# A change to a kernel

A Trainium2 kernel in raw Bass for eight cores. Each change is traced through the code before it is run; then its result is given, and at the end why.

## The inputs

From the reference program:

~~~python
D_MODEL = 1024
BATCH = 8
SEQ = 2048
DEPTH = 2
HEAD_DIM = 64
POOL_GROUPS = 4
POOL_WINDOWS = (2, 4, 8, 16)
POOL_GROUP_DIM = 128
POOL_WIDTH = POOL_GROUPS * POOL_GROUP_DIM
DIFF_HEADS = 4
DIFF_QK = DIFF_HEADS * 2 * HEAD_DIM
DIFF_V_DIM = 2 * HEAD_DIM
DIFF_V = DIFF_HEADS * DIFF_V_DIM
FOX_HEADS = 8
FOX_QK = FOX_HEADS * HEAD_DIM
FOX_V = FOX_HEADS * HEAD_DIM
N_BRANCH = 3
BRANCH_WIDTH = 512
ROT_DIM = HEAD_DIM // 4
ROPE_THETA = 500000.0
Q_BLOCK = 128
PLE_DIM = 256
N_GROUPS = 4
EXPERTS_PER_GROUP = 4
N_EXPERTS = N_GROUPS * EXPERTS_PER_GROUP
TOP_K = 2
D_EXPERT = 256
RMS_EPS = 1e-6
IN_SPLITS = (POOL_WIDTH, DIFF_QK, DIFF_QK, DIFF_V, FOX_QK, FOX_QK, FOX_V, FOX_HEADS, N_BRANCH * D_MODEL)
IN_WIDTH = sum(IN_SPLITS)
def setup_inputs(seed: int = 0) -> dict:
    key = jax.random.key(seed)
    ks = jax.random.split(key, 32)
    f32 = jnp.float32
    L, D = DEPTH, D_MODEL
    def nrm(k, shape, scale):
        return jax.random.normal(k, shape, f32) * scale
    def gain(k, shape):
        return 1.0 + 0.05 * jax.random.normal(k, shape, f32)
    return {
        "x": nrm(ks[0], (BATCH, SEQ, D), 1.0),
        "p": nrm(ks[1], (L, BATCH, SEQ, PLE_DIM), 1.0),
        "positions": jnp.broadcast_to(jnp.arange(SEQ, dtype=jnp.int32), (BATCH, SEQ)),
        "attn_norm_g": gain(ks[2], (L, D)),
        "w_in": nrm(ks[3], (L, D, IN_WIDTH), D ** -0.5),
        "pool_w": nrm(ks[4], (L, POOL_GROUPS, POOL_GROUP_DIM, POOL_GROUP_DIM), POOL_GROUP_DIM ** -0.5),
        "pool_scale": gain(ks[5], (L, POOL_WIDTH)),
        "diff_qn_g": gain(ks[6], (L, HEAD_DIM)),
        "diff_kn_g": gain(ks[7], (L, HEAD_DIM)),
        "diff_lambda": nrm(ks[8], (L, 4, HEAD_DIM), 0.1),
        "diff_subln_g": gain(ks[9], (L, DIFF_V_DIM)),
        "fox_qn_g": gain(ks[10], (L, HEAD_DIM)),
        "fox_kn_g": gain(ks[11], (L, HEAD_DIM)),
        "fox_forget_b": 2.0 + 0.1 * jax.random.normal(ks[12], (L, FOX_HEADS), f32),
        "w_branch": nrm(ks[13], (L, N_BRANCH, BRANCH_WIDTH, D), BRANCH_WIDTH ** -0.5),
        "w_out": nrm(ks[14], (L, D, D), D ** -0.5),
        "ffn_norm_g": gain(ks[15], (L, D)),
        "w_route_group": nrm(ks[16], (L, D, N_GROUPS), D ** -0.5),
        "b_route_group": nrm(ks[17], (L, N_GROUPS), 0.01),
        "w_route_expert": nrm(ks[18], (L, D, N_EXPERTS), D ** -0.5),
        "b_route_expert": nrm(ks[19], (L, N_EXPERTS), 0.01),
        "moe_w_gate": nrm(ks[20], (L, N_EXPERTS, D, D_EXPERT), D ** -0.5),
        "moe_w_up": nrm(ks[21], (L, N_EXPERTS, D, D_EXPERT), D ** -0.5),
        "moe_w_down": nrm(ks[22], (L, N_EXPERTS, D_EXPERT, D), D_EXPERT ** -0.5),
        "ple_norm_g": gain(ks[23], (L, D)),
        "w_ple_gate": nrm(ks[24], (L, D, D), D ** -0.5),
        "w_ple": nrm(ks[25], (L, PLE_DIM, D), PLE_DIM ** -0.5),
    }
~~~

## The kernel

This version passes the check below. Parts that the changes do not touch are left out, as marked.

~~~python
import contextlib
import math
import numpy as np
import concourse.bass as bass
import concourse.mybir as mybir
from concourse.bass_utils import run_bass_kernel_spmd
# ... lines 7 to 12 stand in the diff
S = 2048
D = 1024
NT = 16
NQ = 4
# ... lines 17 to 22 stand in the diff
        self.sem, self.name, self.table, self.n = sem, name, table, 0
    def up(self, *key):
        return self.add(1, key)
    def dma(self, *key):
        return self.add(16, key)
    def add(self, by, key):
# ... lines 29 to 31 left out
    def at(self, *key):
        return self.sem, self.table.get((self.name,) + key, 1) if self.table.get("counting") else self.table[(self.name,) + key]
# ... lines 34 to 40 left out
def emit(nc, NL, layer0, table):
    def din(name, shape, dt=F32):
        return nc.dram_tensor(name, list(shape), dt, kind="ExternalInput").ap()
# ... lines 44 to 59 left out
    ffn_g_d = din("ffn_norm_g", [NL, D])
    wrg_d = din("w_route_group", [NL, D, 4])
# ... lines 62 to 74 stand in the diff
        es.enter_context(nc.allow_non_contiguous_dma(reason="tiny per-layer parameter vectors"))
        def sb(name, shape, dt):
            return es.enter_context(nc.sbuf_tensor(name, list(shape), dt))
        def sig(name):
            return Sig(es.enter_context(nc.semaphore(name)), name, table)
        x_sb = sb("x_sb", [128, NT, D], F32)
        hT = sb("hT", [128, 8, S], BF16)
        wsl = [sb("wsl%d" % i, [128, 4096], BF16) for i in range(2)]
        yT = sb("yT", [128, 12, S], BF16)
        R16 = sb("R16", [128, 8192], BF16)
        PR = sb("PR", [128, 8, 512], BF16)
        TFa = sb("TFa", [128, 4, 512], F32)
        TF = [TFa[:, i, :] for i in range(4)]
        TB = [sb("TB%d" % i, [128, 1024], BF16) for i in range(2)]
        g_bc = TFa[:, 0:2, :].rearrange("p a c -> p (a c)")
        ident_f = sb("ident_f", [128, 128], F32)
        ones_f = sb("ones_f", [128, 128], F32)
        tri_f = sb("tri_f", [128, 128], F32)
        sel_last = sb("sel_last", [128, 128], F32)
        ident_b = sb("ident_b", [128, 128], BF16)
# ... lines 95 to 103 left out
        Gc = sb("Gc", [128, NT, 8], F32)
        Gend = sb("Gend", [128, NT, 8], F32)
# ... lines 106 to 112 stand in the diff
        ic16 = sb("ic16", [128, 4, 16], F32)
        lamt = TFa[:, 3, 0:256]
# ... lines 115 to 118 left out
        TB1f = TB[1][:].bitcast(F32)
        LG = TB1f[:, 0:64].rearrange("p (t c) -> p t c", c=4)
        RP = TB1f[:, 64:128].rearrange("p (t c) -> p t c", c=4)
        RS = TB1f[:, 128:256].rearrange("p (a t) -> p a t", a=8)
        LE = TFa[:, 2, 0:256].rearrange("p (t c) -> p t c", c=16)
# ... lines 124 to 130 stand in the diff
        sn = sb("sn", [128, 48], F32)
        PSa = es.enter_context(nc.psum_tensor("PSa", [128, 8, 512], F32))
        pb = [PSa[:, i, :] for i in range(8)]
        def pbb(i):
            return pb[i].bitcast(BF16)
        R16f = R16[:].bitcast(F32)
# ... lines 137 to 143 left out
        U = [R16f[:, i * 528:(i + 1) * 528] for i in range(3)]
        DB = R16[:, 4096:4608]
        QK = R16[:, 0:4096].rearrange("p (a s) -> p a s", a=2)
        Vu = R16[:, 4096:8192].rearrange("p (t c) -> p t c", t=NT)
# ... lines 148 to 158 stand in the diff
        def tsl(t):
            return slice(t * 128, (t + 1) * 128)
        def qsl(q):
            return slice(q * 512, (q + 1) * 512)
        const_pool, const_dve, rope_dve, rope_act, pos_pe = sig("const_pool"), sig("const_dve"), sig("rope_dve"), sig("rope_act"), sig("pos_pe")
        x_load = [sig("x_load%d" % i) for i in range(4)]
        x_store = [sig("x_store%d" % i) for i in range(4)]
        pos_load, gain_load, qkg_load, ffb_load = sig("pos_load"), sig("gain_load"), [sig("qkg_load%d" % i) for i in range(2)], sig("ffb_load")
# ... lines 167 to 173 stand in the diff
        fz_mm, z_dve, z_act, zsum_mm, G_dve, Gsel_mm = (sig(n) for n in ("fz_mm", "z_dve", "z_act", "zsum_mm", "G_dve", "Gsel_mm"))
        pu_mm, pu_halo, pu_act, pu_sum, pu_diff, pw_mm, pw_act = (sig(n) for n in ("pu_mm", "pu_halo", "pu_act", "pu_sum", "pu_diff", "pw_mm", "pw_act"))
        qkv_mm, qk_sq, qk_sum, qk_rs, qk_norm, qk_gain, qk_cast, qk_rot, qk_tp, qk_copy, v_copy, bias_dve = (
            sig(n) for n in ("qkv_mm", "qk_sq", "qk_sum", "qk_rs", "qk_norm", "qk_gain", "qk_cast", "qk_rot", "qk_tp", "qk_copy", "v_copy", "bias_dve"))
# ... lines 178 to 186 stand in the diff
        LAST = {q: 2 * (q + 1) * (q + 2) - 1 for q in range(NQ)}
        def br_no(half, dc, n, q):
            return ((half * 4 + dc) * 3 + n) * 4 + q
        slot_order = []
        slot_end = []
        for li_ in range(NL):
            slot_order.append(("pool", li_))
            slot_end.append((pu_mm, (li_, 15)))
            for u_ in UNITS:
                slot_order.append(("unit", li_, u_))
                slot_end.append((qkv_mm, (li_, u_, 3)))
# ... lines 198 to 206 stand in the diff
        slot_no = {k: i for i, k in enumerate(slot_order)}
        def slot_free(e, *use):
            n = slot_no[use]
            if n >= 2:
                s, key = slot_end[n - 2]
                e.wait_ge(*s.at(*key))
        def w_view(use, a, n):
            return wsl[slot_no[use] % 2][:, 0:n].rearrange("p (k c) -> p k c", k=a)
        def x_final(e, li, n, t):
            if n == 0 and li == 0:
                e.wait_ge(*x_load[t // 4].at())
            elif n == 0:
                e.wait_ge(*x_ple.at(li - 1, t, 1))
# ... lines 220 to 226 stand in the diff
            e.dma_start(out=g_bc, in_=norm_g[n][li].partition_broadcast(128)).then_inc(*gain_load.dma(li, n))
        def norm_act(e, li, n):
# ... lines 229 to 240 left out
        def norm_dve(e, li, n):
            for t in range(NT):
                e.wait_ge(*sq_done.at(li, n, t))
                e.tensor_reduce(sn[:, t:t + 1], TB[t % 2][:], AX.X, ALU.add).then_inc(*sum_done.up(li, n, t))
            e.wait_ge(*root_done.at(li, n))
            e.reciprocal(sn[:, 32:48], sn[:, 16:32]).then_inc(*rinv_done.up(li, n))
# ... lines 247 to 252 stand in the diff
        def norm_pe(e, li, n):
            for t in range(NT):
# ... lines 255 to 262 stand in the diff
            for i, (qg, kg) in enumerate(((dqg_d, dkg_d), (fqg_d, fkg_d))):
                e.dma_start(out=qkg[i][:, 0:64], in_=qg[li].partition_broadcast(128)).then_inc(*qkg_load[i].dma(li, 0))
                e.dma_start(out=qkg[i][:, 64:128], in_=qg[li].partition_broadcast(128)).then_inc(*qkg_load[i].dma(li, 1))
                e.dma_start(out=qkg[i][:, 128:192], in_=kg[li].partition_broadcast(128)).then_inc(*qkg_load[i].dma(li, 2))
# ... lines 267 to 345 left out
        def pooling_pe(e, li):
            use = ("pool", li)
            wv = w_view(use, 8, 4096)
            e.wait_ge(*wsl_load[slot_no[use] % 2].at(use))
            e.wait_ge(*poolw_load.at(li))
            for it in range(16):
# ... lines 352 to 354 left out
                for k in range(8):
                    ins = e.matmul(pb[4 + it % 2], wv[:, k, g * 128:(g + 1) * 128], hT[:, k, qsl(q)], start=(k == 0), stop=(k == 7))
                ins.then_inc(*pu_mm.up(li, it))
                e.wait_ge(*pu_diff.at(li, it))
                if it:
                    e.wait_ge(*pw_act.at(li, it - 1))
# ... lines 361 to 366 stand in the diff
                if it:
                    e.wait_ge(*pu_diff.at(li, it - 1))
                    e.wait_ge(*pu_halo.at(li, it - 1, 1))
                e.copy(U[0][:, 16:528], pb[4 + it % 2]).then_inc(*pu_act.up(li, it))
                e.wait_ge(*pw_mm.at(li, it))
                e.activation(yT[:, g, qsl(q)], pb[6], AF.Copy, scale=pools[:, g:g + 1]).then_inc(*pw_act.up(li, it))
        def pooling_dve(e, li):
# ... lines 374 to 378 left out
            for it in range(16):
# ... lines 380 to 383 left out
                src, sh = U[0], 1
                for step in range(g + 1):
# ... lines 386 to 388 left out
                    src, sh = dst, 2 * sh
# ... lines 390 to 398 left out
        def unit_pool(e, li, u):
# ... lines 400 to 403 left out
            wv = w_view(use, 8, 3072)
            sem = wsl_load[slot_no[use] % 2]
            slot_free(e, *use)
# ... lines 407 to 412 stand in the diff
            return PR[:, 0:2, :].rearrange("p a c -> p (a c)"), PRf[:, 1024:2048], PRf[:, 512:1024], 48
# ... lines 414 to 416 left out
        def proj_mm(e, li, u, tg):
            wv = w_view(("unit", li, u), 8, 3072)
# ... lines 419 to 747 left out
        def branch_dve(e, li):
            for half in range(2):
# ... lines 750 to 769 left out
                for t in range(NT):
                    for cg in range(2):
                        e.wait_ge(*out_mm.at(li, half, t, cg))
                        e.tensor_tensor(x_sb[:, t, cg * 512:(cg + 1) * 512], x_sb[:, t, cg * 512:(cg + 1) * 512], pb[4 + (2 * t + cg) % 4], ALU.add).then_inc(*x_out.up(li, half, t, cg))
# ... lines 774 to 783 stand in the diff
            e.dma_start(out=b_r[:, 0:4], in_=brg_d[li].partition_broadcast(128)).then_inc(*br_load.dma(li, 0))
            e.dma_start(out=b_r[:, 4:20], in_=bre_d[li].partition_broadcast(128)).then_inc(*br_load.dma(li))
        def route_pe(e, li):
            e.wait_ge(*wr_load.at(li))
            e.wait_ge(*hT_done.at(li, 1, NT - 1))
            for t in range(NT):
# ... lines 790 to 800 stand in the diff
            e.wait_ge(*r_dve.at(li, "de"))
            e.activation(RA, RA, AF.Exp).then_inc(*r_act.up(li, 1))
        def route_dve(e, li):
            def bc4(ap):
                return ap.unsqueeze(2).to_broadcast([128, NT, 4])
# ... lines 806 to 810 left out
            e.tensor_tensor(LG, pl[:, :, 0:4], b_r[:, 0:4].unsqueeze(1).to_broadcast([128, NT, 4]), ALU.add).then_inc(*r_dve.up(li, "lg"))
            e.tensor_tensor(LE, pl[:, :, 4:20], b_r[:, 4:20].unsqueeze(1).to_broadcast([128, NT, 16]), ALU.add).then_inc(*r_dve.up(li, "le"))
            e.wait_ge(*r_dve.at(li, "le"))
            e.tensor_reduce(gmax, LG, AX.X, ALU.max).then_inc(*r_dve.up(li, "gmax"))
# ... lines 815 to 824 stand in the diff
            e.wait_ge(*r_dve.at(li, "lsel"))
            e.tensor_reduce(m1, LE, AX.X, ALU.max).then_inc(*r_dve.up(li, "m1"))
            e.wait_ge(*r_dve.at(li, "m1"))
# ... lines 828 to 831 left out
            e.tensor_reduce(m2, RB, AX.X, ALU.max).then_inc(*r_dve.up(li, "m2"))
# ... lines 833 to 838 left out
            e.tensor_reduce(wsum, RA, AX.X, ALU.add).then_inc(*r_dve.up(li, "wsum"))
            e.wait_ge(*r_dve.at(li, "wsum"))
            e.tensor_tensor(coef, wsum, gsum, ALU.mult).then_inc(*r_dve.up(li, "den"))
            e.wait_ge(*r_dve.at(li, "den"))
# ... lines 843 to 939 stand in the diff
                if t >= 2:
                    e.wait_ge(*pt_act.at(li, t - 2))
                for k in range(2):
                    ins = e.transpose(pbb(2 + t % 2)[:, k * 128:(k + 1) * 128], PB[:, t, k * 128:(k + 1) * 128], ident_b[:])
# ... lines 944 to 947 left out
            for cg in range(2):
                use = ("ple", li, cg)
                wv = w_view(use, 8, 4096)
                e.wait_ge(*wsl_load[slot_no[use] % 2].at(use))
                for t in range(NT):
# ... lines 953 to 956 left out
                    for k in range(8):
                        ins = e.matmul(pb[ba], hT[:, k, tsl(t)], wv[:, k, :], start=(k == 0), stop=(k == 7))
# ... lines 959 to 984 left out
        def const_of_pool(e):
# ... lines 986 to 992 left out
            e.affine_select(sel_last[:], ones_f[:], [[0, 128]], ALU.is_equal, 0.0, base=-127, channel_multiplier=1).then_inc(*const_pool.up(1))
# ... lines 994 to 999 stand in the diff
            e.wait_ge(*const_pool.at(2))
            for g in range(4):
# ... lines 1002 to 1007 stand in the diff
            e.tensor_copy(post[:], pb[0][:, 0:NT]).then_inc(*rope_dve.up("post"))
# ... lines 1009 to 1070 left out
        def _(e):
            const_of_dve(e)
            for li in range(NL):
# ... lines 1074 to 1078 left out
                    unit_dve(e, li, u)
                branch_dve(e, li)
# ... lines 1081 to 1086 stand in the diff
        def _(e):
            const_of_pool(e)
            for li in range(NL):
                params_pool(e, li)
                pooling_pool(e, li)
                for u in UNITS:
                    unit_pool(e, li, u)
# ... lines 1094 to 1099 stand in the diff
        def _(e):
# ... lines 1101 to 1111 stand in the diff
                e.dma_start(out=ov[:, 4 * i:4 * i + 4, :], in_=x_sb[:, 4 * i:4 * i + 4, :]).then_inc(*x_store[i].dma())
            for i in range(4):
# ... lines 1114 to 1120 stand in the diff
    key = (NL, layer0)
    if key not in _CACHE:
        _CACHE[key] = build_program(NL, layer0)
    return _CACHE[key]
def _run(xin, inputs, layers):
    NL = len(layers)
    l0 = layers[0]
    nc = _prog(NL, l0)
    shared = {}
    for n in W_NAMES:
        a = np.asarray(inputs[n], dtype=np.float32)[l0:l0 + NL]
# ... lines 1132 to 1137 stand in the diff
    for b in range(8):
        m = dict(shared)
# ... lines 1140 to 1152 left out
~~~

## The check

Each version is built for the chip and then run in the instruction-level simulator with its race detector on. The run must end, and the outputs must be finite and agree with the reference within bounds. A version can fail by a data race, a semaphore race, a deadlock, NaN or inf, wrong values, a read of memory that it has not written, or a refusal by the build. The simulator fills memory that was never written with NaN and refuses most reads of bytes that still belong to an earlier tile.

## Change 1, to the kernel above

~~~diff
--- before.py
+++ after.py
@@ -7,6 +7,7 @@
 F32 = mybir.dt.float32
 BF16 = mybir.dt.bfloat16
 I32 = mybir.dt.int32
+U32 = mybir.dt.uint32
 AF = mybir.ActivationFunctionType
 ALU = mybir.AluOpType
 AX = mybir.AxisListType
@@ -17,6 +18,8 @@
 INW = 6664
 EPS = 1e-6
 BIG = 30000.0
+NJ = 7
+HC = 1032
 O_POOL, O_DQ, O_DK, O_DV, O_FQ, O_FK, O_FV, O_FZ, O_GZ = 0, 512, 1024, 1536, 2048, 2560, 3072, 3584, 3592
 class Sig:
     def __init__(self, sem, name, table):
@@ -62,13 +65,16 @@
     brg_d = din("b_route_group", [NL, 4])
     wre_d = din("w_route_expert", [NL, D, 16])
     bre_d = din("b_route_expert", [NL, 16])
-    mg_d = din("moe_w_gate", [NL, 16, D, 256])
-    mu_d = din("moe_w_up", [NL, 16, D, 256])
-    md_d = din("moe_w_down", [NL, 16, 256, D])
+    wgu_d = din("moe_w_gu", [NL, 2048, 4096])
+    wdn_d = din("moe_w_dn", [NL, 2048, 2048])
     ple_g_d = din("ple_norm_g", [NL, D])
     wpg_d = din("w_ple_gate", [NL, D, D])
     wp_d = din("w_ple", [NL, 256, D])
     out_d = nc.dram_tensor("out", [S, D], F32, kind="ExternalOutput").ap()
+    wgu_s = [nc.dram_tensor("wgu_s%d" % i, [2048, 4096], BF16).ap() for i in range(NL)]
+    wdn_s = [nc.dram_tensor("wdn_s%d" % i, [2048, 2048], BF16).ap() for i in range(NL)]
+    h_s = nc.dram_tensor("h_s", [NJ * 512, HC], BF16).ap()
+    y_s = nc.dram_tensor("y_s", [NJ * 512, D], F32).ap()
     norm_g = (attn_g_d, ffn_g_d, ple_g_d)
     es = contextlib.ExitStack()
     with es:
@@ -106,7 +112,7 @@
         zz2 = TFa[:, 2, 0:128]
         zz = zz2.rearrange("p (t c) -> p t c", c=8)
         carry = TFa[:, 2, 128:256].rearrange("p (t c) -> p t c", c=8)
-        biasu = sb("biasu", [128, 2, NT, NT], F32)
+        biasu = sb("biasu", [128, 2, NT, 8], F32)
         wfz = sb("wfz", [128, 8, 8], BF16)
         poolw = sb("poolw", [128, 4, 128], BF16)
         pools = sb("pools", [128, 4], F32)
@@ -124,7 +130,19 @@
         RA = TFa[:, 2, 256:512].rearrange("p (t c) -> p t c", c=16)
         RB = TFa[:, 3, 0:256].rearrange("p (t c) -> p t c", c=16)
         comb = TFa[:, 3, 256:512].rearrange("p (t c) -> p t c", c=16)
-        gmax, gsum, m1, m2, wsum, coef = (RS[:, i, :] for i in range(6))
+        OH = TB1f[:, 256:320].rearrange("p (t c) -> p t c", c=4)
+        PX = [TB1f[:, 320 + 96 * i:416 + 96 * i].rearrange("p (t c) -> p t c", c=4) for i in range(2)]
+        kc = sb("kc", [128, 48], F32)
+        tie_w, thr, tile_row, wbase = kc[:, 0:4], kc[:, 4:8], kc[:, 8:15], kc[:, 16:20]
+        lower = kc[:, 20:36].rearrange("p (a b) -> p a b", a=4)
+        rt = sb("rt", [128, 64], F32)
+        rt44 = rt[:, 0:16].rearrange("p (a b) -> p a b", a=4)
+        ntile, gbase, gend = rt[:, 16:20], rt[:, 20:24], rt[:, 24:28]
+        rt73 = rt[:, 28:49].rearrange("p (a b) -> p a b", a=NJ)
+        tgrp, rpos = rt[:, 49:56], sb("rpos", [128, NT], F32)
+        pos_u = sb("pos_u", [128, NT], U32)
+        widx = sb("widx", [128, NJ, 4], U32)
+        gmax, gsum, m1, m2, wsum, coef, rmx = (RS[:, i, :] for i in range(7))
         halo = sb("halo", [128, 16], F32)
         post = sb("post", [128, NT], F32)
         invf = sb("invf", [128, 8], F32)
@@ -148,11 +166,20 @@
         M4 = R16[:].rearrange("p (c s) -> p c s", c=4)
         PRf = PR[:].rearrange("p a c -> p (a c)").bitcast(F32)
         WO = PR[:].rearrange("p a c -> p (a c)").rearrange("p (c d) -> p c d", c=4)
-        combT = R16f[0:16, 0:2048]
-        selE = R16f[0:16, 2048:4096].rearrange("p (e m) -> p e m", e=16)
         yTf = yT[:].rearrange("p a s -> p (a s)")
-        ACT4 = yTf[:, 0:16384].rearrange("p (c s) -> p c s", c=8)
-        WD = yTf[:, 16384:24576].rearrange("p (e f d) -> p e f d", e=4, f=2)
+        yTff = yTf.bitcast(F32)
+        hrow = yTf[:, 0:NT * HC].rearrange("p (t c) -> p t c", c=HC)
+        hcomb = yTff[:, 0:NT * HC // 2].rearrange("p (t c) -> p t c", c=HC // 2)[:, :, 512:516]
+        hTs = [yTf[:, 4096 * i:4096 * (i + 1)].rearrange("p (k s) -> p k s", k=8) for i in range(2)]
+        ACT4 = [yTf[:, 8192 + 4096 * i:8192 + 4096 * (i + 1)].rearrange("p (c s) -> p c s", c=8) for i in range(2)]
+        hs = yTf[:, 16512:16512 + 4 * HC].rearrange("p (t c) -> p t c", c=HC)
+        hs_comb = yTff[:, 8256:8256 + 2 * HC].rearrange("p (t c) -> p t c", c=HC // 2)[:, :, 512:516]
+        combT = yTff[0:4, 10320:10832]
+        YS = [PRf[:, 0:1024], PRf[:, 1024:2048], yTff[:, 10832:11856]]
+        yg = [yTff[:, 1024 * i:1024 * (i + 1)] for i in range(8)]
+        hTf = hT[:].rearrange("p k s -> p (k s)")
+        GU = [w[:].rearrange("p (k c) -> p k c", k=8) for w in wsl] + [hTf[:, 4096 * i:4096 * (i + 1)].rearrange("p (k c) -> p k c", k=8) for i in range(4)]
+        WD = [R16[:, 2048 * i:2048 * (i + 1)].rearrange("p (f d) -> p f d", f=2) for i in range(4)]
         PB = R16[:, 0:4096].rearrange("p (t c) -> p t c", t=NT)
         PT = R16[:, 4096:8192].rearrange("p (k s) -> p k s", k=2)
         WP = PR[:].rearrange("p a c -> p (a c)")[:, 0:2048].rearrange("p (k d) -> p k d", k=2)
@@ -167,7 +194,10 @@
         lam_load, subg_load, pools_load = sig("lam_load"), sig("subg_load"), sig("pools_load")
         poolw_load, wfz_load = sig("poolw_load"), sig("wfz_load")
         wsl_load = [sig("wsl_load%d" % i) for i in range(2)]
-        wo_load, wr_load, br_load, wd_load = sig("wo_load"), sig("wr_load"), sig("br_load"), [sig("wd_load%d" % i) for i in range(4)]
+        wo_load, wr_load, br_load = sig("wo_load"), sig("wr_load"), sig("br_load")
+        gu_load, wd_load = [sig("gu_load%d" % i) for i in range(6)], [sig("wd_load%d" % i) for i in range(4)]
+        conv, zero_store, h_scat, hs_load = sig("conv"), sig("zero_store"), sig("h_scat"), sig("hs_load")
+        y_store, yg_load = [sig("y_store%d" % i) for i in range(3)], [sig("yg_load%d" % i) for i in range(8)]
         pe_in_load, wp_load = sig("pe_in_load"), sig("wp_load")
         sq_done, sum_done, root_done, rinv_done, hn_done, htp_done, hT_done = (sig(n) for n in ("sq_done", "sum_done", "root_done", "rinv_done", "hn_done", "htp_done", "hT_done"))
         lam_dve, lam_act = sig("lam_dve"), sig("lam_act")
@@ -178,9 +208,10 @@
         s_mm, e_act, mask_dve, av_mm = sig("s_mm"), sig("e_act"), sig("mask_dve"), sig("av_mm")
         l_act, o_dve, d_dve, d_sq, d_mm, d_act, y_dve = (sig(n) for n in ("l_act", "o_dve", "d_dve", "d_sq", "d_mm", "d_act", "y_dve"))
         gate_mm, br_mm, gate_act, br_dve, out_mm, x_out = (sig(n) for n in ("gate_mm", "br_mm", "gate_act", "br_dve", "out_mm", "x_out"))
-        r_mm, r_dve, r_act, ct_mm, ct_dve, sel_pool = (sig(n) for n in ("r_mm", "r_dve", "r_act", "ct_mm", "ct_dve", "sel_pool"))
-        cb_mm, cb_act, eg_mm, eu_mm, eg_act, eu_dve, ea_dve, ed_mm, x_moe = (
-            sig(n) for n in ("cb_mm", "cb_act", "eg_mm", "eu_mm", "eg_act", "eu_dve", "ea_dve", "ed_mm", "x_moe"))
+        r_mm, r_dve, r_act, rank_mm = (sig(n) for n in ("r_mm", "r_dve", "r_act", "rank_mm"))
+        cb_mm, cb_act, eg_mm, eu_mm, eg_act, eu_dve, ea_dve, ed_mm, y_ev, x_moe = (
+            sig(n) for n in ("cb_mm", "cb_act", "eg_mm", "eu_mm", "eg_act", "eu_dve", "ea_dve", "ed_mm", "y_ev", "x_moe"))
+        hs_tp, hs_copy, ct_mm, ct_act = sig("hs_tp"), sig("hs_copy"), sig("ct_mm"), sig("ct_act")
         pt_mm, pt_act, lg_mm, lp_mm, lg_act, lp_dve, x_ple = (sig(n) for n in ("pt_mm", "pt_act", "lg_mm", "lp_mm", "lg_act", "lp_dve", "x_ple"))
         UNITS = range(8)
         STEPS = [(q, kb) for q in range(NQ) for kb in range(4 * (q + 1))]
@@ -198,9 +229,6 @@
             for b_ in range(24):
                 slot_order.append(("branch", li_, b_))
                 slot_end.append((br_mm, (li_, 4 * b_ + 3)))
-            for ex_ in range(16):
-                slot_order.append(("expert", li_, ex_))
-                slot_end.append((eu_mm, (li_, ex_, 3, 1)))
             for cg_ in range(2):
                 slot_order.append(("ple", li_, cg_))
                 slot_end.append((lg_mm, (li_, cg_, 15)))
@@ -220,7 +248,7 @@
             elif n == 1:
                 e.wait_ge(*x_out.at(li, 1, t, 1))
             else:
-                e.wait_ge(*x_moe.at(li, 3, t, 1))
+                e.wait_ge(*x_moe.at(li, t))
         def norm_sp(e, li, n):
             if n or li:
                 x_final(e, li, n, NT - 1)
@@ -247,6 +275,9 @@
             e.wait_ge(*rinv_done.at(li, n))
             e.wait_ge(*gain_load.at(li, n))
             for t in range(NT):
+                if n == 1:
+                    e.scalar_tensor_tensor(hrow[:, t, 0:D], x_sb[:, t, :], sn[:, 32 + t:33 + t], g_bc, ALU.mult, ALU.mult).then_inc(*hn_done.up(li, n, t))
+                    continue
                 if t >= 2:
                     e.wait_ge(*htp_done.at(li, n, t - 2))
                 e.scalar_tensor_tensor(TB[t % 2][:], x_sb[:, t, :], sn[:, 32 + t:33 + t], g_bc, ALU.mult, ALU.mult).then_inc(*hn_done.up(li, n, t))
@@ -255,8 +286,9 @@
                 e.wait_ge(*hn_done.at(li, n, t))
                 if t >= 2:
                     e.wait_ge(*hT_done.at(li, n, t - 2))
+                src = hrow[:, t, :] if n == 1 else TB[t % 2]
                 for k in range(8):
-                    ins = e.transpose(pbb(t % 2)[:, k * 128:(k + 1) * 128], TB[t % 2][:, k * 128:(k + 1) * 128], ident_b[:])
+                    ins = e.transpose(pbb(t % 2)[:, k * 128:(k + 1) * 128], src[:, k * 128:(k + 1) * 128], ident_b[:])
                 ins.then_inc(*htp_done.up(li, n, t))
         def params_sp(e, li):
             e.wait_ge(*rinv_done.at(li, 0))
@@ -361,6 +393,8 @@
                 e.matmul(pb[6], poolw[:, g, :], DB[:, 0:512], start=True, stop=True).then_inc(*pw_mm.up(li, it))
         def pooling_act(e, li):
             e.wait_ge(*pools_load.at(li))
+            if li == 0:
+                e.wait_ge(*zero_store.at())
             for it in range(16):
                 g, q = divmod(it, NQ)
                 e.wait_ge(*pu_mm.at(li, it))
@@ -407,6 +441,9 @@
             e.dma_start(out=wv[:, :, 0:128], in_=w_in_v[:, :, oq + j * 128:oq + (j + 1) * 128]).then_inc(*sem.dma(use, 0))
             e.dma_start(out=wv[:, :, 128:256], in_=w_in_v[:, :, ok + j * 128:ok + (j + 1) * 128]).then_inc(*sem.dma(use, 1))
             e.dma_start(out=wv[:, :, 256:384], in_=w_in_v[:, :, ov + j * 128:ov + (j + 1) * 128]).then_inc(*sem.dma(use))
+            rows = slice(256 * u, 256 * (u + 1))
+            e.dma_start(out=wgu_s[li][rows], in_=wgu_d[li, rows]).then_inc(*conv.dma(li, u, 0))
+            e.dma_start(out=wdn_s[li][rows], in_=wdn_d[li, rows]).then_inc(*conv.dma(li, u, 1))
         def qk_scratch(tg):
             if tg % 2 == 0:
                 return TFa[:, 0, :].bitcast(BF16), TFa[:, 2:4, :].rearrange("p a c -> p (a c)"), TFa[:, 1, :], 0
@@ -774,10 +811,6 @@
         def route_pool(e, li):
             e.dma_start(out=w_r[:, :, 0:4], in_=wrg_d[li].rearrange("(k p) c -> p k c", p=128)).then_inc(*wr_load.dma(li, 0))
             e.dma_start(out=w_r[:, :, 4:20], in_=wre_d[li].rearrange("(k p) c -> p k c", p=128)).then_inc(*wr_load.dma(li))
-            e.wait_ge(*out_mm.at(li, 1, NT - 1, 1))
-            e.memset(R16f[0:16, 2048:4096], 1.0).then_inc(*sel_pool.up(li, 0))
-            e.wait_ge(*sel_pool.at(li, 0))
-            e.affine_select(R16f[0:16, 2048:4096], R16f[0:16, 2048:4096], [[-1, 16], [0, 128]], ALU.is_equal, 0.0, base=0, channel_multiplier=1).then_inc(*sel_pool.up(li, 1))
         def route_sp(e, li):
             if li:
                 e.wait_ge(*rinv_done.at(li, 1))
@@ -790,11 +823,9 @@
                 for k in range(8):
                     ins = e.matmul(pb[0][:, t * 20:(t + 1) * 20], hT[:, k, tsl(t)], w_r[:, k, :], start=(k == 0), stop=(k == 7))
             ins.then_inc(*r_mm.up(li))
-            e.wait_ge(*r_dve.at(li, "comb"))
-            for t in range(NT):
-                ins = e.transpose(pb[1 + t // 4][0:16, (t % 4) * 128:(t % 4 + 1) * 128], comb[:, t, :], ident_f[:])
-                if t % 4 == 3:
-                    ins.then_inc(*ct_mm.up(li, t // 4))
+            e.wait_ge(*r_dve.at(li, "onehot"))
+            e.matmul(pb[1][:, 0:64], tri_f[:], OH.rearrange("p t c -> p (t c)"), start=True, stop=True)
+            e.matmul(pb[1][:, 64:128], ones_f[:], OH.rearrange("p t c -> p (t c)"), start=True, stop=True).then_inc(*rank_mm.up(li))
         def route_act(e, li):
             e.wait_ge(*r_dve.at(li, "dg"))
             e.activation(RA[:, :, 0:4], RA[:, :, 0:4], AF.Exp).then_inc(*r_act.up(li, 0))
@@ -815,10 +846,18 @@
             e.wait_ge(*r_dve.at(li, "gmax"))
             e.tensor_tensor(RA[:, :, 0:4], LG, bc4(gmax), ALU.subtract).then_inc(*r_dve.up(li, "dg"))
             e.tensor_tensor(RP, LG, bc4(gmax), ALU.is_ge).then_inc(*r_dve.up(li, "gsel"))
+            e.memset(TB1f[:, 320:512], 0.0).then_inc(*r_dve.up(li, "pad"))
+            e.wait_ge(*r_dve.at(li, "gsel"))
+            e.tensor_tensor(OH, RP, tie_w.unsqueeze(1).to_broadcast([128, NT, 4]), ALU.mult).then_inc(*r_dve.up(li, "tie"))
+            e.wait_ge(*r_dve.at(li, "tie"))
+            e.tensor_reduce(rmx, OH, AX.X, ALU.max).then_inc(*r_dve.up(li, "first"))
+            e.wait_ge(*r_dve.at(li, "first"))
+            e.tensor_tensor(OH, OH, bc4(rmx), ALU.is_equal).then_inc(*r_dve.up(li, "onehot"))
             e.wait_ge(*r_act.at(li, 0))
             e.tensor_reduce(gsum, RA[:, :, 0:4], AX.X, ALU.add).then_inc(*r_dve.up(li, "gsum"))
             e.wait_ge(*r_dve.at(li, "gsum"))
-            e.tensor_scalar(RP, RP, 1.0, BIG, ALU.subtract, ALU.mult).then_inc(*r_dve.up(li, "gbias"))
+            e.wait_ge(*r_dve.at(li, "onehot"))
+            e.tensor_scalar(RP, OH, 1.0, BIG, ALU.subtract, ALU.mult).then_inc(*r_dve.up(li, "gbias"))
             e.wait_ge(*r_dve.at(li, "gbias"))
             e.tensor_tensor(LE.rearrange("p t (g x) -> p (t g) x", g=4), LE.rearrange("p t (g x) -> p (t g) x", g=4),
                             RP.rearrange("p t g -> p (t g)").unsqueeze(2).to_broadcast([128, NT * 4, 4]), ALU.add).then_inc(*r_dve.up(li, "lsel"))
@@ -843,97 +882,175 @@
             e.reciprocal(coef, coef).then_inc(*r_dve.up(li, "coef"))
             e.wait_ge(*r_dve.at(li, "coef"))
             e.tensor_tensor(comb, RA, bc16(coef), ALU.mult).then_inc(*r_dve.up(li, "comb"))
+            e.wait_ge(*r_dve.at(li, "comb"))
+            e.tensor_reduce(hcomb, comb.rearrange("p t (g x) -> p t x g", g=4), AX.X, ALU.add).then_inc(*r_dve.up(li, "hcomb"))
+            rank = pb[1][:, 0:64].rearrange("p (t c) -> p t c", c=4)
+            total = pb[1][:, 64:128].rearrange("p (t c) -> p t c", c=4)
+            e.wait_ge(*rank_mm.at(li))
+            e.tensor_copy(PX[0][:, 8:24, :], total).then_inc(*r_dve.up(li, "scan", 0))
             for i in range(4):
-                e.wait_ge(*ct_mm.at(li, i))
-                e.tensor_copy(combT[:, qsl(i)], pb[1 + i][0:16, :]).then_inc(*ct_dve.up(li, i))
+                e.wait_ge(*r_dve.at(li, "scan", i))
+                e.tensor_tensor(PX[1 - i % 2][:, 8:24, :], PX[i % 2][:, 8:24, :], PX[i % 2][:, 8 - 2 ** i:24 - 2 ** i, :], ALU.add).then_inc(*r_dve.up(li, "scan", i + 1))
+            e.wait_ge(*r_dve.at(li, "scan", 4))
+            upto = PX[0][:, 8:24, :]
+            e.tensor_tensor(rt44, PX[0][:, 23, :].unsqueeze(2).to_broadcast([128, 4, 4]), thr.unsqueeze(1).to_broadcast([128, 4, 4]), ALU.is_gt).then_inc(*r_dve.up(li, "full"))
+            e.wait_ge(*r_dve.at(li, "full"))
+            e.tensor_reduce(ntile, rt44, AX.X, ALU.add).then_inc(*r_dve.up(li, "ntile"))
+            e.tensor_tensor(upto, upto, total, ALU.subtract).then_inc(*r_dve.up(li, "before"))
+            e.wait_ge(*r_dve.at(li, "before"))
+            e.tensor_tensor(rt44, lower, ntile.unsqueeze(1).to_broadcast([128, 4, 4]), ALU.mult).then_inc(*r_dve.up(li, "below"))
+            e.tensor_tensor(upto, upto, rank, ALU.add).then_inc(*r_dve.up(li, "rank"))
+            e.wait_ge(*r_dve.at(li, "rank"))
+            e.tensor_reduce(gbase, rt44, AX.X, ALU.add).then_inc(*r_dve.up(li, "gbase"))
+            e.wait_ge(*r_dve.at(li, "gbase"))
+            e.tensor_tensor(upto, upto, gbase.unsqueeze(1).to_broadcast([128, NT, 4]), ALU.add).then_inc(*r_dve.up(li, "row"))
+            e.scalar_tensor_tensor(gend, ntile, 512.0, gbase, ALU.mult, ALU.add).then_inc(*r_dve.up(li, "gend"))
+            e.wait_ge(*r_dve.at(li, "gend"))
+            e.tensor_tensor(upto, upto, OH, ALU.mult).then_inc(*r_dve.up(li, "own"))
+            e.tensor_tensor(rt73, tile_row.unsqueeze(2).to_broadcast([128, NJ, 3]), gend[:, 0:3].unsqueeze(1).to_broadcast([128, NJ, 3]), ALU.is_ge).then_inc(*r_dve.up(li, "past"))
+            e.wait_ge(*r_dve.at(li, "past"))
+            e.tensor_reduce(rpos[:], upto, AX.X, ALU.add).then_inc(*r_dve.up(li, "rpos"))
+            e.tensor_reduce(tgrp, rt73, AX.X, ALU.add).then_inc(*r_dve.up(li, "tgrp"))
+            e.wait_ge(*r_dve.at(li, "tgrp"))
+            e.tensor_scalar(pos_u[:], rpos[:], -1.0, None, ALU.add).then_inc(*r_dve.up(li, "pos"))
+            e.scalar_tensor_tensor(widx[:], tgrp.unsqueeze(2).to_broadcast([128, NJ, 4]), 512.0, wbase.unsqueeze(1).to_broadcast([128, NJ, 4]), ALU.mult, ALU.add).then_inc(*r_dve.up(li, "widx"))
         def expert_pool(e, li):
-            for ex in range(16):
-                use = ("expert", li, ex)
-                wv = w_view(use, 8, 4096)
-                sem = wsl_load[slot_no[use] % 2]
-                slot_free(e, *use)
-                e.dma_start(out=wv[:, :, 0:256], in_=mg_d[li, ex].rearrange("(k p) f -> p k f", p=128)).then_inc(*sem.dma(use, 0))
-                e.dma_start(out=wv[:, :, 256:512], in_=mu_d[li, ex].rearrange("(k p) f -> p k f", p=128)).then_inc(*sem.dma(use))
-                if ex >= 4:
-                    e.wait_ge(*ed_mm.at(li, ex // 4 - 1, NT - 1, 1))
-                e.dma_start(out=WD[:, ex % 4], in_=md_d[li, ex].rearrange("(f p) d -> p f d", p=128)).then_inc(*wd_load[ex % 4].dma(li, ex // 4))
+            if li == 0:
+                e.wait_ge(*zero_store.at())
+            e.wait_ge(*r_dve.at(li, "widx"))
+            for t in range(NT):
+                e.indirect_dma_start(out=h_s, out_offset=bass.IndirectOffsetOnAxis(ap=pos_u[:, t:t + 1], axis=0), in_=hrow[:, t, :], in_offset=None).then_inc(*h_scat.dma(li, t))
+            e.wait_ge(*r_mm.at(li))
+            e.wait_ge(*conv.at(li, 7, 1))
+            for n in range(4 * NJ):
+                j, e4 = divmod(n, 4)
+                if n >= 6:
+                    e.wait_ge(*eu_mm.at(li, n - 6, 1))
+                e.indirect_dma_start(out=GU[n % 6].rearrange("p k c -> p (k c)"), out_offset=None, in_=wgu_s[li], in_offset=bass.IndirectOffsetOnAxis(ap=widx[:, j, e4:e4 + 1], axis=0)).then_inc(*gu_load[n % 6].dma(li, n))
+                if n >= 4:
+                    e.wait_ge(*ed_mm.at(li, j - 1, 3, 1))
+                e.indirect_dma_start(out=WD[e4].rearrange("p f d -> p (f d)"), out_offset=None, in_=wdn_s[li], in_offset=bass.IndirectOffsetOnAxis(ap=widx[:, j, e4:e4 + 1], axis=0)).then_inc(*wd_load[e4].dma(li, j))
+        def expert_sp(e, li):
+            e.wait_ge(*h_scat.at(li, NT - 1))
+            for j in range(NJ):
+                if j == 0:
+                    e.dma_start(out=hs, in_=h_s[0:512].rearrange("(t p) c -> p t c", p=128)).then_inc(*hs_load.dma(li, 0))
+                if j + 1 < NJ:
+                    e.wait_ge(*ct_mm.at(li, j))
+                    e.dma_start(out=hs, in_=h_s[512 * (j + 1):512 * (j + 2)].rearrange("(t p) c -> p t c", p=128)).then_inc(*hs_load.dma(li, j + 1))
+                for tt in range(4):
+                    ix = 4 * j + tt
+                    e.wait_ge(*y_ev.at(li, j, tt, 1))
+                    e.dma_start(out=y_s[512 * j + 128 * tt:512 * j + 128 * (tt + 1)], in_=YS[ix % 3]).then_inc(*y_store[ix % 3].dma(li, ix))
+        def sorted_pe(e, li, j):
+            e.wait_ge(*hs_load.at(li, j))
+            if j >= 2:
+                e.wait_ge(*y_ev.at(li, j - 2, 3, 1))
+            for tt in range(4):
+                if tt >= 2:
+                    e.wait_ge(*hs_copy.at(li, j, tt - 2))
+                for k in range(8):
+                    ins = e.transpose(pbb(4 + tt % 2)[:, k * 128:(k + 1) * 128], hs[:, tt, k * 128:(k + 1) * 128], ident_b[:])
+                ins.then_inc(*hs_tp.up(li, j, tt))
+            for tt in range(4):
+                ins = e.transpose(pb[6][0:4, tt * 128:(tt + 1) * 128], hs_comb[:, tt, :], ident_f[:])
+            ins.then_inc(*ct_mm.up(li, j))
+        def sorted_act(e, li, j):
+            for tt in range(4):
+                e.wait_ge(*hs_tp.at(li, j, tt))
+                e.copy(hTs[j % 2][:, :, tt * 128:(tt + 1) * 128], pbb(4 + tt % 2).rearrange("p (k c) -> p k c", k=8)).then_inc(*hs_copy.up(li, j, tt))
+            e.wait_ge(*ct_mm.at(li, j))
+            e.copy(combT, pb[6][0:4, :]).then_inc(*ct_act.up(li, j))
         def expert_pe(e, li):
-            e.wait_ge(*sel_pool.at(li, 1))
-            e.wait_ge(*ct_dve.at(li, 3))
-            for ex in range(16):
-                use = ("expert", li, ex)
-                wv = w_view(use, 8, 4096)
-                e.wait_ge(*wsl_load[slot_no[use] % 2].at(use))
-                for q in range(NQ):
-                    n = 4 * ex + q
+            sorted_pe(e, li, 0)
+            for j in range(NJ):
+                e.wait_ge(*ct_act.at(li, j))
+                for e4 in range(4):
+                    n = 4 * j + e4
+                    wv = GU[n % 6]
+                    e.wait_ge(*gu_load[n % 6].at(li, n))
                     if n:
                         e.wait_ge(*cb_act.at(li, n - 1))
-                    e.matmul(pb[7], selE[:, ex, :], combT[:, qsl(q)], start=True, stop=True).then_inc(*cb_mm.up(li, n))
+                    e.matmul(pb[7], ident_f[0:4, e4:e4 + 1].to_broadcast([4, 128]), combT, start=True, stop=True).then_inc(*cb_mm.up(li, n))
                     for fc in range(2):
                         if n:
                             e.wait_ge(*eg_act.at(li, n - 1, fc))
                         for k in range(8):
-                            ins = e.matmul(pb[2 * fc], wv[:, k, fc * 128:(fc + 1) * 128], hT[:, k, qsl(q)], start=(k == 0), stop=(k == 7))
+                            ins = e.matmul(pb[2 * fc], wv[:, k, fc * 128:(fc + 1) * 128], hTs[j % 2][:, k, :], start=(k == 0), stop=(k == 7))
                         ins.then_inc(*eg_mm.up(li, n, fc))
                         if n:
                             e.wait_ge(*eu_dve.at(li, n - 1, fc))
                         for k in range(8):
-                            ins = e.matmul(pb[2 * fc + 1], wv[:, k, 256 + fc * 128:256 + (fc + 1) * 128], hT[:, k, qsl(q)], start=(k == 0), stop=(k == 7))
-                        ins.then_inc(*eu_mm.up(li, ex, q, fc))
-                if ex % 4 < 3:
-                    continue
-                g4 = ex // 4
+                            ins = e.matmul(pb[2 * fc + 1], wv[:, k, 256 + fc * 128:256 + (fc + 1) * 128], hTs[j % 2][:, k, :], start=(k == 0), stop=(k == 7))
+                        ins.then_inc(*eu_mm.up(li, n, fc))
+                if j + 1 < NJ:
+                    sorted_pe(e, li, j + 1)
                 for e4 in range(4):
-                    e.wait_ge(*wd_load[e4].at(li, g4))
-                for t in range(NT):
-                    if t % 4 == 0:
-                        e.wait_ge(*ea_dve.at(li, 4 * ex + t // 4, 1))
+                    e.wait_ge(*wd_load[e4].at(li, j))
+                e.wait_ge(*ea_dve.at(li, 4 * j + 3, 1))
+                for tt in range(4):
                     for cg in range(2):
-                        ix = 2 * t + cg
+                        ix = 2 * tt + cg
                         if ix >= 3:
-                            e.wait_ge(*x_moe.at(li, g4, (ix - 3) // 2, (ix - 3) % 2))
-                        elif g4:
-                            e.wait_ge(*x_moe.at(li, g4 - 1, NT - 1, 1))
+                            e.wait_ge(*y_ev.at(li, j, (ix - 3) // 2, (ix - 3) % 2))
+                        elif j + 1 < NJ:
+                            e.wait_ge(*(hs_copy.at(li, j + 1, 2 + ix) if ix < 2 else ct_act.at(li, j + 1)))
+                        elif ix == 0:
+                            e.wait_ge(*y_ev.at(li, j - 1, 3, 1))
                         for c in range(8):
-                            ins = e.matmul(pb[4 + ix % 3], ACT4[:, c, tsl(t)], WD[:, c // 2, c % 2, cg * 512:(cg + 1) * 512], start=(c == 0), stop=(c == 7))
-                        ins.then_inc(*ed_mm.up(li, g4, t, cg))
+                            ins = e.matmul(pb[4 + ix % 3], ACT4[j % 2][:, c, tt * 128:(tt + 1) * 128], WD[c // 2][:, c % 2, cg * 512:(cg + 1) * 512], start=(c == 0), stop=(c == 7))
+                        ins.then_inc(*ed_mm.up(li, j, tt, cg))
         def expert_act(e, li):
-            for n in range(64):
-                e.wait_ge(*cb_mm.at(li, n))
-                if n:
-                    e.wait_ge(*ea_dve.at(li, n - 1, 1))
-                e.copy(TF[3], pb[7]).then_inc(*cb_act.up(li, n))
-                for fc in range(2):
-                    e.wait_ge(*eg_mm.at(li, n, fc))
-                    e.activation(TF[fc], pb[2 * fc], AF.Silu).then_inc(*eg_act.up(li, n, fc))
+            sorted_act(e, li, 0)
+            for j in range(NJ):
+                for e4 in range(4):
+                    n = 4 * j + e4
+                    e.wait_ge(*cb_mm.at(li, n))
+                    if n:
+                        e.wait_ge(*ea_dve.at(li, n - 1, 1))
+                    e.copy(TF[3], pb[7]).then_inc(*cb_act.up(li, n))
+                    for fc in range(2):
+                        e.wait_ge(*eg_mm.at(li, n, fc))
+                        e.activation(TF[fc], pb[2 * fc], AF.Silu).then_inc(*eg_act.up(li, n, fc))
+                if j + 1 < NJ:
+                    sorted_act(e, li, j + 1)
         def expert_dve(e, li):
-            for ex in range(16):
-                g4, e4 = divmod(ex, 4)
-                if e4 == 0 and g4:
-                    pass
-                for q in range(NQ):
-                    n = 4 * ex + q
+            for j in range(NJ):
+                for e4 in range(4):
+                    n = 4 * j + e4
                     for fc in range(2):
                         e.wait_ge(*eg_act.at(li, n, fc))
-                        e.wait_ge(*eu_mm.at(li, ex, q, fc))
+                        e.wait_ge(*eu_mm.at(li, n, fc))
                         e.tensor_tensor(TF[fc], TF[fc], pb[2 * fc + 1], ALU.mult).then_inc(*eu_dve.up(li, n, fc))
                         e.wait_ge(*eu_dve.at(li, n, fc))
                         e.wait_ge(*cb_act.at(li, n))
-                        e.tensor_tensor(ACT4[:, e4 * 2 + fc, qsl(q)], TF[fc], TF[3], ALU.mult).then_inc(*ea_dve.up(li, n, fc))
-                if e4 < 3:
-                    continue
-                for t in range(NT):
+                        e.tensor_tensor(ACT4[j % 2][:, e4 * 2 + fc, :], TF[fc], TF[3], ALU.mult).then_inc(*ea_dve.up(li, n, fc))
+                for tt in range(4):
+                    ix = 4 * j + tt
+                    if ix >= 3:
+                        e.wait_ge(*y_store[ix % 3].at(li, ix - 3))
                     for cg in range(2):
-                        e.wait_ge(*ed_mm.at(li, g4, t, cg))
-                        e.tensor_tensor(x_sb[:, t, cg * 512:(cg + 1) * 512], x_sb[:, t, cg * 512:(cg + 1) * 512], pb[4 + (2 * t + cg) % 3], ALU.add).then_inc(*x_moe.up(li, g4, t, cg))
+                        e.wait_ge(*ed_mm.at(li, j, tt, cg))
+                        e.tensor_copy(YS[ix % 3][:, cg * 512:(cg + 1) * 512], pb[4 + (2 * tt + cg) % 3]).then_inc(*y_ev.up(li, j, tt, cg))
+        def combine_pool(e, li):
+            e.wait_ge(*eu_mm.at(li, 25, 1))
+            for cg in range(2):
+                use = ("ple", li, cg)
+                e.dma_start(out=w_view(use, 8, 4096), in_=wpg_d[li].rearrange("(k p) c -> p k c", p=128)[:, :, cg * 512:(cg + 1) * 512]).then_inc(*wsl_load[slot_no[use] % 2].dma(use))
+            for i in range(3):
+                e.wait_ge(*y_store[(4 * NJ - 1 - i) % 3].at(li, 4 * NJ - 1 - i))
+            for t in range(NT):
+                if t >= 8:
+                    e.wait_ge(*x_moe.at(li, t - 8))
+                e.indirect_dma_start(out=yg[t % 8], out_offset=None, in_=y_s, in_offset=bass.IndirectOffsetOnAxis(ap=pos_u[:, t:t + 1], axis=0)).then_inc(*yg_load[t % 8].dma(li, t))
+        def combine_dve(e, li):
+            for t in range(NT):
+                e.wait_ge(*yg_load[t % 8].at(li, t))
+                e.tensor_tensor(x_sb[:, t, :], x_sb[:, t, :], yg[t % 8], ALU.add).then_inc(*x_moe.up(li, t))
         def ple_pool(e, li):
-            e.wait_ge(*ed_mm.at(li, 3, NT - 1, 1))
+            e.wait_ge(*ed_mm.at(li, NJ - 1, 3, 1))
             e.dma_start(out=PB, in_=p_d[li].rearrange("(t p) c -> p t c", p=128)).then_inc(*pe_in_load.dma(li))
             e.dma_start(out=WP, in_=wp_d[li].rearrange("(k p) d -> p k d", p=128)).then_inc(*wp_load.dma(li))
-            for cg in range(2):
-                use = ("ple", li, cg)
-                slot_free(e, *use)
-                e.dma_start(out=w_view(use, 8, 4096), in_=wpg_d[li].rearrange("(k p) c -> p k c", p=128)[:, :, cg * 512:(cg + 1) * 512]).then_inc(*wsl_load[slot_no[use] % 2].dma(use))
         def ple_pe(e, li):
             e.wait_ge(*pe_in_load.at(li))
             for t in range(NT):
@@ -994,6 +1111,12 @@
             e.wait_ge(*const_pool.at(1))
             e.tensor_copy(ident_b[:], ident_f[:])
             e.tensor_copy(tri_b[:], tri_f[:])
+            e.iota(tie_w, [[-1, 4]], base=4, channel_multiplier=0, allow_small_or_imprecise_dtypes=True)
+            e.iota(thr, [[512, 4]], base=0, channel_multiplier=0, allow_small_or_imprecise_dtypes=True)
+            e.iota(tile_row, [[512, NJ]], base=0, channel_multiplier=0, allow_small_or_imprecise_dtypes=True)
+            e.iota(wbase, [[128, 4]], base=0, channel_multiplier=1, allow_small_or_imprecise_dtypes=True)
+            e.iota(lower, [[1, 4], [-1, 4]], base=0, channel_multiplier=0, allow_small_or_imprecise_dtypes=True)
+            e.memset(hrow[:, 0, :], 0.0)
             e.iota(ic16[:], [[0, 4], [1, 16]], base=1, channel_multiplier=0, allow_small_or_imprecise_dtypes=True)
             e.iota(invf[:], [[1, 8]], base=0, channel_multiplier=0, allow_small_or_imprecise_dtypes=True).then_inc(*const_pool.up(2))
         def const_of_dve(e):
@@ -1002,6 +1125,7 @@
                 e.tensor_scalar(ic16[:, g, :], ic16[:, g, :], float(2 ** (g + 1)), None, ALU.min).then_inc(*const_dve.up(g))
             e.wait_ge(*const_dve.at(3))
             e.reciprocal(ic16[:], ic16[:]).then_inc(*const_dve.up(4))
+            e.tensor_scalar(lower, lower, 0.0, 512.0, ALU.is_gt, ALU.mult).then_inc(*const_dve.up(5))
             e.wait_ge(*pos_load.at())
             e.tensor_copy(posf, posi).then_inc(*rope_dve.up("posf"))
             e.wait_ge(*pos_pe.at())
@@ -1081,6 +1205,7 @@
                 norm_dve(e, li, 1)
                 route_dve(e, li)
                 expert_dve(e, li)
+                combine_dve(e, li)
                 norm_dve(e, li, 2)
                 ple_dve(e, li)
         @block.gpsimd
@@ -1094,6 +1219,7 @@
                 branch_pool(e, li)
                 route_pool(e, li)
                 expert_pool(e, li)
+                combine_pool(e, li)
                 ple_pool(e, li)
             e.wait_ge(*wsl_load[slot_no[("ple", NL - 1, 1)] % 2].at(("ple", NL - 1, 1)))
         @block.sync
@@ -1101,11 +1227,14 @@
             for i in range(4):
                 e.dma_start(out=x_sb[:, 4 * i:4 * i + 4, :], in_=xv[:, 4 * i:4 * i + 4, :]).then_inc(*x_load[i].dma())
             e.dma_start(out=posi, in_=pos_d).then_inc(*pos_load.dma())
+            e.wait_ge(*const_pool.at(2))
+            e.dma_start(out=h_s.rearrange("(j p) c -> p j c", p=128), in_=hrow[:, 0:1, :].to_broadcast([128, 4 * NJ, HC])).then_inc(*zero_store.dma())
             for li in range(NL):
                 norm_sp(e, li, 0)
                 params_sp(e, li)
                 norm_sp(e, li, 1)
                 route_sp(e, li)
+                expert_sp(e, li)
                 norm_sp(e, li, 2)
             for i in range(4):
                 e.wait_ge(*x_ple.at(NL - 1, 4 * i + 3, 1))
@@ -1114,7 +1243,7 @@
                 e.wait_ge(*x_store[i].at())
 W_NAMES = ["attn_norm_g", "w_in", "pool_w", "pool_scale", "diff_qn_g", "diff_kn_g", "diff_lambda", "diff_subln_g",
            "fox_qn_g", "fox_kn_g", "fox_forget_b", "w_branch", "w_out", "ffn_norm_g", "w_route_group", "b_route_group",
-           "w_route_expert", "b_route_expert", "moe_w_gate", "moe_w_up", "moe_w_down", "ple_norm_g", "w_ple_gate", "w_ple"]
+           "w_route_expert", "b_route_expert", "ple_norm_g", "w_ple_gate", "w_ple"]
 _CACHE = {}
 FUSED = True
 def _prog(NL, layer0):
@@ -1132,6 +1261,10 @@
         if n == "diff_lambda":
             a = a.reshape(NL, 256)
         shared[n] = np.ascontiguousarray(a)
+    gu = [np.asarray(inputs[n], dtype=np.float32)[l0:l0 + NL].reshape(NL, 16, 8, 128, 256).transpose(0, 1, 3, 2, 4) for n in ("moe_w_gate", "moe_w_up")]
+    shared["moe_w_gu"] = np.ascontiguousarray(np.concatenate(gu, axis=-1).reshape(NL, 2048, 4096))
+    dn = np.asarray(inputs["moe_w_down"], dtype=np.float32)[l0:l0 + NL].reshape(NL, 16, 2, 128, D).transpose(0, 1, 3, 2, 4)
+    shared["moe_w_dn"] = np.ascontiguousarray(dn.reshape(NL, 2048, 2048))
     p = np.asarray(inputs["p"], dtype=np.float32)
     pos = np.asarray(inputs["positions"], dtype=np.int32)
     in_maps = []
~~~

### Trace

1. Hunks in order.
- `U32`, `NJ = 7` and `HC = 1032` are added. Packed weight inputs replace the three MoE inputs. DRAM scratch `wgu_s`, `wdn_s`, `h_s` and `y_s` is new.
- `biasu` goes from [128,2,16,16] to [128,2,16,8]. `kc`, `rt`, `rpos`, `pos_u` and `widx` are new SBUF. `OH` and `PX` are views in TB[1].
- Views of `yT`, `hT`, `wsl`, `R16` and `PR` are redrawn.
- Semaphores for gathers, scatter, stores and sorted tiles are added. Expert slots leave `slot_order`.
- Norm 1 writes `hrow` instead of TB. `pooling_act` waits on `zero_store`. `unit_pool` adds two casting DMAs.
- Routing gains a one-hot, a rank matmul in bank 1 and a prefix scan. The expert phase works on 7 tiles of 512 sorted rows. `combine_*` gathers the results back.
- Constants, block order, `W_NAMES` and host packing follow.

2. Space. The new tensors take 192+256+64+64+112 = 688 bytes per partition. `biasu` gives back 1024, so the sum falls. Lines that index `biasu` are left out; whether an index of 8 or more occurs there cannot be seen.

3. View extents. `hrow` is yTf 0:16512. `hTs` is 0:8192 and `ACT4` is 8192:16384. `hs` is 16512:20640, f32 8256:10320. `combT` is f32 10320:10832 and `YS[2]` is 10832:11856, below 12288. `yg` is f32 0:8192. Four `GU` slots fill `hT` exactly (16384) and four `WD` fill R16 (8192). The comb columns 512:516 of a 516-word row are bf16 columns 1024:1032. The extents are consistent.

4. Is `h_s` initialised? `e.memset(hrow[:, 0, :], 0.0)` precedes the Pool iota that carries `const_pool.up(2)`. Each Pool core serves its share in order, so that completion covers the memset. SP waits for it, then broadcasts the zero row to 28 blocks of 128 = 3584 rows. The source repeats but the destination does not. ACT waits `zero_store` before its first `yT` copy, and Pool waits it before the scatters.

5. Norm 1. DVE writes `hrow` after the `x_out` work, which waits on `out_mm`; PE issued its `br_mm` reads of `yT` earlier, and matmuls complete in program order. PE transposes `hrow` after `hn_done`. All 1032 columns are filled, because `hcomb` supplies the last eight.

6. Group choice. `tie_w` is 4,3,2,1, so the max picks the first tied group and `OH` has one 1. `rmx` is RS row 6 of 8. The wait on `tie` also covers `pad`, which is earlier in the same semaphore. `RP` is then rewritten from `OH` after `onehot`. `gsum` still uses all four exponentials.

7. Rank. PE waits `onehot`; two fp32 matmuls with `start=True` share bank 1 on columns 0:64 and 64:128. Does the second flag damage the first? The Trainium skill's PSUM page says that flag clears bits, not data, and neither group accumulates further, so both results stand. DVE waits `rank_mm`.

8. Scan. i=0 reads rows 7:23 of PX[0] and writes PX[1]; i=1 reads 6:22; i=2 reads 4:20; i=3 reads 0:16 and ends in PX[0]. Rows 0:8 of both are zero from `pad`. Row 23 is the group count. `ntile` counts thresholds 0,512,1024,1536 below it, a ceiling. Four groups summing to 2048 need at most 7 tiles, matching `NJ`.

9. Positions. `lower` is g−h, made 512 where positive, so `gbase` is the sum of earlier tiles. `upto` becomes before + rank + gbase, times `OH`, summed, minus 1. Does `tri_f` give an inclusive rank? Its construction lies in omitted lines; its name and `Gc` point to an inclusive prefix. Each dependent instruction waits on a count that includes its producer: `below` waits `before`, after `ntile`; `own` waits `gend`, after `row`. `rt44` is reused only after the `ntile` reduce has completed.

10. Weight indices. `widx = 512*tgrp + 128*e4 + p`; host rows are (expert, p) with columns (k, 512), gate then up, and down (f, d). This matches `GU` and `WD`. `conv` carries 16 DMAs per layer, and the wait is for the full total at (li,7,1), so no partial count can satisfy it. Casting from Pool is legal, as the DMA page assigns casts to SWDGE.

11. Gather slots. n=0..5 need no wait for an earlier use within the layer, since `r_mm` freed `hT` and `widx` follows `x_out`. n=6 waits `eu_mm(0,1)`, n=27 waits `eu_mm(21,1)`. WD at n=4 waits `ed_mm(0,3,1)`. Each load semaphore has one DMA in flight, because PE consumed the earlier load first.

12. Sorted tile, j=0. SP waits all 16 scatters, loads `hs`; PE transposes through banks 4,5 and puts comb in bank 6. Load 1 waits `ct_mm(0)`, which completes after all reads of `hs`. For j=2 PE waits `y_ev(0,3,1)`, freeing banks 4..6. ACT writes `hTs[0]` at j=2 only after transposes that follow tile 0's matmuls. `combT` is rewritten after `ct_mm(j+1)`, behind tile j's `cb_mm`.

13. Expert matmul. The stationary operand is ident column e4 broadcast to [4,128] against `combT` [4,512], K=4, partition 0 on both; output row is comb of expert e4. TF[3] covers `comb`, but `hcomb` was read long before. `TF[fc]` is protected by `ea_dve(n-1,1)`.

14. Down projection. With a next tile, ix 0,1,2 wait `hs_copy(j+1,2)`, `hs_copy(j+1,3)` and `ct_act(j+1)`, exactly the last readers of banks 4,5,6. At j=6, ix 0 waits `y_ev(5,3,1)`. ix≥3 waits evacuation of ix−3. YS slots wait `y_store(ix-3)`.

15. Is there a cycle? PE's `sorted_pe(j+1)` needs `hs_load(j+1)`, which needs SP past the stores of j−1, hence `y_ev(j-1)`. DVE does that before tile j's products, and PE issued `ed_mm(j-1)` earlier. At tile 6 no load is asked for. The chain advances.

16. Combine. wsl is refilled after `eu_mm(25,1)`; slots 0 and 1 last served n=24 and 25. Stores 27,26,25 cover all three YS semaphores, so `y_s` is complete and PR is free for WP. `yg[t%8]` waits `x_moe(t-8)`. `ple_pool` waits the final `ed_mm` before R16.

17. Two risks stay open. `hrow` carries fp32 comb words as bf16 pairs, so a low half may look like NaN if DMA data is checked by dtype; no arithmetic reads those columns as bf16. The 16 scatters into `h_s` are mutually unordered, yet their row indices are unique by step 9. A detector that treated the whole tensor as written could object.

18. Stale rows of layer 0 in `h_s` for layer 1 are finite and their results are never gathered.

19. Weighing: no printed line yields a fault. The riskiest new access is the reuse of `hrow` bytes by `hTs` and `ACT4`, closed by `e.wait_ge(*h_scat.at(li, NT - 1))`. Forecast: the version is expected to pass, with residual doubt over `biasu` and the checker's view of the scatters.

Verdict before the run: it passes the check (chance of passing: 71 in 100).

### Result

The version produced NaN or inf.

~~~text
NonfiniteError: yT has 2 nan elements, 0.0015140503875968993%
~~~

## Trying a fix

Step 17 found this fault. In `NonfiniteError: yT has 2 nan elements, 0.0015140503875968993%`, 2 over that share is 132096 = 128*1032, one scatter source `hrow[:, t, :]`: low halves of fp32 `hcomb` words read as bf16. An fp32 row view keeps every word finite.

~~~diff
--- before.py
+++ after.py
@@ -74,5 +74,5 @@
     wgu_s = [nc.dram_tensor("wgu_s%d" % i, [2048, 4096], BF16).ap() for i in range(NL)]
     wdn_s = [nc.dram_tensor("wdn_s%d" % i, [2048, 2048], BF16).ap() for i in range(NL)]
-    h_s = nc.dram_tensor("h_s", [NJ * 512, HC], BF16).ap()
+    h_s = nc.dram_tensor("h_s", [NJ * 512, HC // 2], F32).ap()
     y_s = nc.dram_tensor("y_s", [NJ * 512, D], F32).ap()
     norm_g = (attn_g_d, ffn_g_d, ple_g_d)
@@ -170,9 +170,11 @@
         yTff = yTf.bitcast(F32)
         hrow = yTf[:, 0:NT * HC].rearrange("p (t c) -> p t c", c=HC)
-        hcomb = yTff[:, 0:NT * HC // 2].rearrange("p (t c) -> p t c", c=HC // 2)[:, :, 512:516]
+        hrow_f = yTff[:, 0:NT * HC // 2].rearrange("p (t c) -> p t c", c=HC // 2)
+        hcomb = hrow_f[:, :, 512:516]
         hTs = [yTf[:, 4096 * i:4096 * (i + 1)].rearrange("p (k s) -> p k s", k=8) for i in range(2)]
         ACT4 = [yTf[:, 8192 + 4096 * i:8192 + 4096 * (i + 1)].rearrange("p (c s) -> p c s", c=8) for i in range(2)]
         hs = yTf[:, 16512:16512 + 4 * HC].rearrange("p (t c) -> p t c", c=HC)
-        hs_comb = yTff[:, 8256:8256 + 2 * HC].rearrange("p (t c) -> p t c", c=HC // 2)[:, :, 512:516]
+        hs_f = yTff[:, 8256:8256 + 2 * HC].rearrange("p (t c) -> p t c", c=HC // 2)
+        hs_comb = hs_f[:, :, 512:516]
         combT = yTff[0:4, 10320:10832]
         YS = [PRf[:, 0:1024], PRf[:, 1024:2048], yTff[:, 10832:11856]]
@@ -920,5 +922,5 @@
             e.wait_ge(*r_dve.at(li, "widx"))
             for t in range(NT):
-                e.indirect_dma_start(out=h_s, out_offset=bass.IndirectOffsetOnAxis(ap=pos_u[:, t:t + 1], axis=0), in_=hrow[:, t, :], in_offset=None).then_inc(*h_scat.dma(li, t))
+                e.indirect_dma_start(out=h_s, out_offset=bass.IndirectOffsetOnAxis(ap=pos_u[:, t:t + 1], axis=0), in_=hrow_f[:, t, :], in_offset=None).then_inc(*h_scat.dma(li, t))
             e.wait_ge(*r_mm.at(li))
             e.wait_ge(*conv.at(li, 7, 1))
@@ -935,8 +937,8 @@
             for j in range(NJ):
                 if j == 0:
-                    e.dma_start(out=hs, in_=h_s[0:512].rearrange("(t p) c -> p t c", p=128)).then_inc(*hs_load.dma(li, 0))
+                    e.dma_start(out=hs_f, in_=h_s[0:512].rearrange("(t p) c -> p t c", p=128)).then_inc(*hs_load.dma(li, 0))
                 if j + 1 < NJ:
                     e.wait_ge(*ct_mm.at(li, j))
-                    e.dma_start(out=hs, in_=h_s[512 * (j + 1):512 * (j + 2)].rearrange("(t p) c -> p t c", p=128)).then_inc(*hs_load.dma(li, j + 1))
+                    e.dma_start(out=hs_f, in_=h_s[512 * (j + 1):512 * (j + 2)].rearrange("(t p) c -> p t c", p=128)).then_inc(*hs_load.dma(li, j + 1))
                 for tt in range(4):
                     ix = 4 * j + tt
@@ -1229,5 +1231,5 @@
             e.dma_start(out=posi, in_=pos_d).then_inc(*pos_load.dma())
             e.wait_ge(*const_pool.at(2))
-            e.dma_start(out=h_s.rearrange("(j p) c -> p j c", p=128), in_=hrow[:, 0:1, :].to_broadcast([128, 4 * NJ, HC])).then_inc(*zero_store.dma())
+            e.dma_start(out=h_s.rearrange("(j p) c -> p j c", p=128), in_=hrow_f[:, 0:1, :].to_broadcast([128, 4 * NJ, HC // 2])).then_inc(*zero_store.dma())
             for li in range(NL):
                 norm_sp(e, li, 0)
~~~

Each row becomes 516 fp32 words. A word of two finite bf16 values takes its exponent from the upper one, so it is finite, and the comb words are true fp32. Bytes, row pitch, offsets and semaphores stay the same. The views add no space. The doubt left is a second fault behind the first scatter: the unordered scatters into `h_s`, the gathers, or the later sorted tiles. Chance of passing: 70 in 100.

The patched version passed the check.

The pass confirms that the fp32 typing of `h_s`, the scatter, the two loads and the zero store satisfies the check, and that no second fault shows behind it. The patched version was not run on a chip. The patch moves the same bytes in the same order, so it quiets the check over a program that does the same as before. It gives up no overlap and no part of the change. No hunk was tested alone.

## Why change 1 failed

The deciding rule is inferred from the message and borne out by the pass: the finite check tests elements in the dtype of the access, whatever dtype the bytes were written in.

Before the change no DMA carried these coefficients. `comb` stayed an fp32 view of `TFa`, was transposed as fp32 and was copied to `combT`, an fp32 view of `R16`.

Only the checker objects. Source and destination were both BF16, so there was no cast, and the Trainium skill's DMA page lists memcpy as the default operation. The transposes take columns 0:1024 as bf16, and `hs_comb` reads the rest as fp32.

The trace in hindsight. Step 17 answered its own warning with "no arithmetic reads those columns as bf16", which settles the numerical result but not a finite check on a DMA's source. Step 19 then lost the point: "no printed line yields a fault", with residual doubt only over `biasu` and "the checker's view of the scatters", without naming the NaN reading again.

The odds could be estimated. With `TOP_K = 2`, about two coefficients per row are likely nonzero, so a 128-row scatter carries about 256 nonzero words. Of the 65536 patterns of a low half, 254 are bf16 NaNs. If the low halves are spread evenly, about one per scatter is expected, and sixteen scatters make at least one nearly certain.

Step 18 calls the stale rows "finite"; that holds as fp32 for the coefficients, but need not hold in the bf16 view that `h_s` had before the patched version. The other recounted totals stand: 688 and 1024 bytes, the view ends, 28 blocks and 16 `conv` DMAs.

To carry over. When fp32 words ride inside a bf16 row, check the dtype of every DMA that moves them: under this finite check their low halves are tested as bf16, even if no instruction computes on them as such.
